# A change to a kernel

A Trainium2 kernel in raw Bass. Each change is traced through the code before it is run; then its result is given, and at the end why.

## The inputs

From the reference program:

~~~python
D_MODEL = 1024
BATCH = 1
SEQ = 512
DEPTH = 1
HG_HEADS = 4
HG_KDIM = 128
HG_VDIM = 128
HG_KWIDTH = HG_HEADS * HG_KDIM
HG_WIDTH = HG_HEADS * HG_VDIM
DA_HEADS = 4
DA_HEAD_DIM = 64
DA_WIDTH = DA_HEADS * 2 * DA_HEAD_DIM
MIX_WIDTH = HG_WIDTH + DA_WIDTH
IN_SIZES = (HG_KWIDTH, HG_KWIDTH, HG_WIDTH, HG_WIDTH, DA_WIDTH, DA_WIDTH, DA_WIDTH)
IN_WIDTH = sum(IN_SIZES)
D_FF = -(-8 * D_MODEL // (3 * 256)) * 256
CHUNK = 64
Q_BLOCK = 128
EPS = 1e-6
N_MOD = 6
HEAD_DIM = 64
NSA_HEADS = 8
NSA_KV_GROUPS = 2
NSA_REP = NSA_HEADS // NSA_KV_GROUPS
SB_HEADS = 8
CMP_BLOCK = 32
CMP_STRIDE = 16
CMP_HIDDEN = 2 * HEAD_DIM
SEL_BLOCK = 64
SEL_TOPK = 8
WINDOW = 512
SEL_Q_CHUNK = 64
D_FF_2 = -(-8 * D_MODEL // (3 * 256)) * 256
RMS_EPS = 1e-6
NEG_INF = -1e30
FORCE_PRIORITY = 1e4
ATTN_SCALE = 1.0 / math.sqrt(HEAD_DIM)
NSA_Q_DIM = NSA_HEADS * HEAD_DIM
NSA_KV_DIM = 6 * NSA_KV_GROUPS * HEAD_DIM
NSA_GATE_DIM = 3 * NSA_HEADS
SB_QKV_DIM = 3 * SB_HEADS * HEAD_DIM
def setup_inputs(seed=0):
    out = dict(first_inputs(seed))
    for name, value in second_inputs(seed + 1).items():
        if name != "x":
            out[name + "_2"] = value
    return out
def setup_inputs(seed=0):
    import zlib
    import numpy as np
    out = dict(_drawn_inputs(seed))
    spreads = {}
    factors = {'b_ada': 4.121,
     'norm1_w': 7.383,
     'hgrn_gnorm_w': 8.0,
     'diff_lambda_q1': 4.001,
     'diff_lambda_k1': 64.0,
     'diff_lambda_q2': 64.0,
     'diff_subln_w': 64.0,
     'norm2_w': 8.0,
     'cmp_pos_k_2': 200.0,
     'cmp_pos_v_2': 23.843,
     'diff_lambda_k2': 8.0}
    for name, (base, spread) in spreads.items():
        noise = np.random.default_rng([zlib.crc32(name.encode()), seed]).standard_normal(out[name].shape)
        drawn = base * np.exp(spread * noise) if base else spread * noise
        out[name] = __import__('jax').numpy.asarray(drawn.astype(out[name].dtype))
    for name, factor in factors.items():
        out[name] = (out[name] * factor).astype(out[name].dtype)
    return out
~~~

## The kernel

This version passes the check below. Parts that the changes do not touch are left out, as marked.

~~~python
import itertools
from contextlib import ExitStack
import concourse.bass as bass
from concourse import mybir
F32 = mybir.dt.float32
F32R = mybir.dt.float32r
I32 = mybir.dt.int32
ALU = mybir.AluOpType
ACT = mybir.ActivationFunctionType
AX_X = mybir.AxisListType.X
ds = bass.ds
P = 128
# ... lines 13 to 15 left out
KT = D // P
F = 2816
FT = F // P
# ... lines 19 to 38 left out
U1, H1, Y1 = 0, 1, 1
FRONT, FSLOTS, MSLOTS = 8, 8, 4
class Phase:
    def __init__(self, name, iters, units, act, dve):
        self.name, self.iters, self.units, self.act, self.dve = name, iters, units, act, dve
# ... lines 44 to 52 left out
    for ph in order:
        ph.u0, ph.a0, ph.d0 = u, a, d
        u, a, d = u + ph.iters * ph.units, a + ph.iters * ph.act, d + ph.iters * ph.dve
    return {ph.name: ph for ph in order}, u
def build(nc, t_in, out):
    PH, UNITS = plan()
    ctx = ExitStack()
    with ctx:
        base = 1280
        here = [base]
        def at(name, shape, dt=F32, where=None):
            n = 4
            for s in shape[1:]:
                n *= s
            off = here[0] if where is None else where
            if where is None:
                here[0] += (n + 31) // 32 * 32
            return nc.alloc_sbuf_tensor_at(name, shape, dt, offset=off)
        res = at("res", [P, KT, T])
        u_at = here[0]
        uh = at("uh", [P, KT, T], F32R)
        ul = at("ul", [P, KT, T], F32R)
        wraw = at("wraw", [P, 2, KT * P])
# ... lines 76 to 95 left out
        r_at = here[0]
        K2 = 4 * T
# ... lines 98 to 107 left out
        mixl = at("mixl", [P, KT, T], F32R, where=r_at + 36 * K2)
        h_at = r_at + 28 * K2
# ... lines 110 to 121 left out
        vd1 = at("vd1", [P, 2, T], where=r_at)
        junk1 = at("junk1", [P, T], where=r_at + 2 * K2)
        clamped = at("clamped", [P, T], where=r_at + 3 * K2)
        hh = at("hh", [P, FT, T], F32R, where=r_at)
        hl = at("hl", [P, FT, T], F32R, where=r_at + FT * K2)
        sg = at("sg", [P, 2, T], where=r_at + 2 * FT * K2)
        hf = at("hf", [P, 2, T], where=r_at + 2 * FT * K2 + 2 * K2)
        qa = at("qa", [P, 4, T], where=r_at)
        kdup = at("kdup", [P, 2, GROUPS, T], where=r_at + 4 * K2)
        qkvb = at("qkvb", [P, 12, T], where=r_at + 8 * K2)
        vsw = at("vsw", [P, 2, T], where=r_at + 20 * K2)
        vbt = at("vbt", [P, 4, T], where=r_at + 22 * K2)
        wct = at("wct", [P, GROUPS, T], where=r_at + 26 * K2)
        mih = at("mih", [P, KT, T], F32R, where=r_at + 28 * K2)
        mil = at("mil", [P, KT, T], F32R, where=r_at + 36 * K2)
        w1c = at("w1c", [P, 2, 16, P], where=r_at + 28 * K2)
        kds = at("kds", [P, 2, GROUPS, T], where=r_at + 36 * K2)
        vswT = at("vswT", [P, 2, T], where=r_at + 40 * K2)
        gateT = at("gateT", [P, T], where=r_at + 42 * K2)
# ... lines 141 to 148 left out
        wt2 = [at(f"wt2_{n}", [P, T], where=w) for n, w in enumerate((s_at + 6 * K2, s_at + 7 * K2, s_at + 8 * K2,
                                                                     n_at + 7 * K2))]
        kp = [at(f"kp{n}", [P, T], where=w) for n, w in enumerate((n_at, n_at + K2, r_at + 26 * K2, r_at + 27 * K2))]
# ... lines 152 to 160 left out
        yh = at("yh", [P, KT, T], F32R, where=r_at)
        yl = at("yl", [P, KT, T], F32R, where=r_at + 8 * K2)
        gs = at("gs", [P, 8, T], where=r_at)
        ms = at("ms", [P, 2, T], where=r_at + 16 * K2)
        yf = at("yf", [P, 2, T], where=r_at + 18 * K2)
        outb = at("outb", [P, NT, D], where=u_at)
        resw = at("resw", [P, 2, T], where=u_at + 8 * K2)
# ... lines 168 to 173 stand in the diff
        rsh = sm[:, 64:96]
        cmx, csm = sm[:, 96:128], sm[:, 128:160]
        okh = cmx
        hb = tiny[:, 48:50]
        lbs, oml = tiny[:, 0:4], tiny[:, 4:8]
# ... lines 179 to 184 left out
        B = [ctx.enter_context(nc.psum_tensor(f"bank{i}", [P, T], F32)) for i in range(8)]
# ... lines 186 to 189 left out
        f_in = [sem(f"f_in{n}") for n in range(FRONT)]
# ... lines 191 to 196 left out
        w_in = [sem("w_in0"), sem("w_in1")]
        w_hi, w_split = sem("w_hi"), sem("w_split")
        unit_done = sem("unit_done")
        drain_a, drain_v = sem("drain_a"), sem("drain_v")
# ... lines 201 to 207 left out
        h_ok, hh_ok, hl_ok = sem("h_ok"), sem("hh_ok"), sem("hl_ok")
# ... lines 209 to 229 left out
        W = {n: t_in[n] for n in ("w_in", "w_out", "w_ffn_gate", "w_ffn_up", "w_ffn_down", "w_in_2", "w_proj_a_2",
# ... lines 231 to 239 left out
                return tile(W["w_in"], TILES[name][i * PH[name].units + c])
# ... lines 241 to 259 left out
        KV_PARTS = (6, 2, 4, 3, 5)
# ... lines 261 to 277 left out
        def closes(m):
            if not 0 <= m < ATT_TILES:
                return None
            pair, br, _ = work(m)
            return pair if m % 3 == 2 and br != 0 else None
        MOD_AFTER = {PH["a1"].u0 + n + 1: [15 + n] for n in range(1, 13)}
# ... lines 284 to 335 left out
        def over(eng, name, body, peel=False, part=None):
            a, b = part or (0, PH[name].iters)
            if peel and a == 0:
                body(0)
                a = 1
            if b == a + 1:
                body(a)
            elif b > a:
                with eng.Fori(a, b) as i:
                    body(i)
# ... lines 346 to 354 left out
        def _(sp):
            def load_unit(ph, i, c):
# ... lines 357 to 359 left out
                sp.wait_ge(w_split, u - 1)
                sp.dma_start(wraw[:, slot, 0:nk * P], src).then_inc(w_in[slot], 16)
            def load_mod(j):
                if j < 16 + MSLOTS:
                    sp.wait_ge(unit_done, FRONT + U1)
# ... lines 365 to 378 left out
            def load_front_unit(n):
                src, nk = unit_source("in1", n // 2, n % 2, sp.snap)
                sp.dma_start(wraw[:, n, :] if n < 2 else fraw[n - 2][:], src).then_inc(f_in[n], 16)
# ... lines 382 to 397 left out
            def gemm(name, tail=None):
                ph = PH[name]
                def body(i):
                    for c in range(ph.units):
                        load_unit(ph, i, c)
                        if isinstance(i, int):
                            load_mods_behind(ph.u0 + i * ph.units + c)
                        if c == 1 and tail and isinstance(i, int) and i == 0:
                            tail()
# ... lines 407 to 445 left out
        def _(g):
# ... lines 447 to 495 left out
            for n, pos in enumerate((POS_K, POS_V)):
# ... lines 497 to 500 left out
                for level, k in enumerate((8, 4, 2, 1)):
# ... lines 502 to 530 left out
        def _(pe):
            def passes(bank, slot, nk, rh, rl, k0, first, last, tiles=None):
                for k in range(nk):
                    if tiles is not None:
                        pe.wait_ge(tiles[0], tiles[1] + k + 1)
                    a = wh[:, slot, k * P:(k + 1) * P]
                    b = wl[:, slot, k * P:(k + 1) * P]
                    nc.tensor.matmul(bank[:], a, rh[:, k0 + k, :], start=(first and k == 0), stop=False)
# ... lines 539 to 574 stand in the diff
                    for c in range(2):
                        slot = take(ph, i, c)
                        pe.wait_ge(drain_v, i * 2 + (ph.d0 + c - 1))
                        first = c == 0 and isinstance(i, int) and i == 0
                        if first:
# ... lines 580 to 601 stand in the diff
                    pe.wait_ge(o_c, k - 1)
                for j in range(NT):
                    mm = nc.tensor.transpose(B[2 + k % 2][:, j * P:(j + 1) * P], resw[:, k % 2, j * P:(j + 1) * P],
                                             ident[:])
                mm.then_inc(o_t, 1)
            def down(name, h_before, tiles_out=False):
                ph = PH[name]
                def body(i):
                    first = isinstance(i, int) and i == 0
                    for t in range(2):
                        pe.wait_ge(drain_v, i * 2 + (ph.d0 + t - 1))
                        if first and t == 0:
                            pe.wait_ge(drain_a, ph.a0)
                        if tiles_out and i:
                            turn_out(2 * i + t - 2)
                        for c, (a, b) in enumerate(DOWN):
                            slot = take(ph, i, 3 * t + c)
                            passes(B[t], slot, b - a, hh, hl, a, c == 0, c == 2,
                                   (hl_ok, h_before + a) if first and t == 0 else None)
                if tiles_out:
                    for i in range(ph.iters):
                        body(i)
                else:
                    over(pe, name, body, peel=True)
# ... lines 626 to 674 left out
            def front_tile(n, k):
# ... lines 676 to 680 left out
                if k == KT - 1:
                    mm.then_inc(unit_done, 1)
            for k in range(KT):
                begun = min(2 * k, FRONT)
                for n in range(begun, min(begun + 2, FRONT)):
                    pe.wait_ge(w_split, n + 1)
# ... lines 687 to 693 left out
            def a1_tiles(x0, x1):
                ph = PH["a1"]
                for n, k in (divmod(x, KT) for x in range(x0, x1)):
                    if k == 0:
                        take(ph, 0, n)
                        pe.wait_ge(drain_a, n + 1 if n < 2 else ph.a0 + n - 1)
# ... lines 700 to 705 left out
                    if k == KT - 1:
                        mm.then_inc(unit_done, 1)
            a1_tiles(0, KT)
            def turn_values(h):
                pe.wait_ge(drain_a, max(FRONT, DRAINED[8 + h]))
# ... lines 711 to 717 left out
            def level_products(p):
# ... lines 719 to 721 left out
                if s_ == 0:
                    pe.wait_ge(drain_a, max(FRONT, DRAINED[h]))
# ... lines 724 to 774 left out
            def da_scores(m):
                h, part = divmod(m, 3)
# ... lines 777 to 780 left out
                if part == 0:
                    pe.wait_ge(drain_a, max(DRAINED[16 + h], DRAINED[20 + h]))
# ... lines 783 to 803 left out
            def da_output(m):
                h, part = divmod(m, 3)
                pe.wait_ge(wt_ok, m + 1)
                if part == 0:
# ... lines 808 to 810 left out
                    else:
                        pe.wait_ge(drain_a, PH["da1"].a0)
# ... lines 813 to 821 left out
            def da_spare(m):
                if m in V_AT:
                    h = V_AT[m]
                    pe.wait_ge(drain_a, DRAINED[24 + h])
# ... lines 826 to 836 left out
            def fill1(m, second):
# ... lines 838 to 840 left out
                if m0 == 0 and not second:
                    take(ph, 0, n)
                    if ph.name == "da1" or n == 0:
                        pe.wait_ge(drain_a, ph.a0 + n)
# ... lines 845 to 849 left out
                rh, rl = (uh, ul) if ph.name == "da1" else (mixh, mixl)
                for k, p in (divmod(x, 3) for x in (range(cut, m1) if second else range(m0, cut))):
                    mm = nc.tensor.matmul(B[1][:], (wl if p == 2 else wh)[:, slot, k * P:(k + 1) * P],
                                          (rl if p == 1 else rh)[:, k, :], start=(k == 0 and p == 0),
                                          stop=(3 * k + p == end - 1))
                if second and m1 == end:
                    mm.then_inc(unit_done, 1)
# ... lines 857 to 866 left out
            def out1_first(t):
                ph = PH["out1a"]
                slot = take(ph, 0, t)
# ... lines 870 to 873 left out
                passes(B[1] if t == 3 else B[t], slot, NT, mixh, mixl, 0, True, False)
# ... lines 875 to 893 left out
            for t in range(KT):
                slot = take(ph, 0, t)
                if t < 3:
                    pe.wait_ge(mx_f, HEADS1 + (3, 4, 2)[t])
                passes(OUT1_BANKS[t], slot, NT, mixh, mixl, NT, t < 3, True, (mx_l, NT) if t == 0 else None)
            norm(1)
# ... lines 900 to 918 stand in the diff
            for n in range(2):
                for jj in range(16):
                    nc.tensor.matmul(B[4 + n][:, 0:GROUPS * NCMP].rearrange("p (g n) -> p g n", g=GROUPS),
                                     w1c[:, n, jj, :],
                                     kds[:, n, :, 2 * jj:2 * jj + CSTRIDE * (NCMP - 1) + 1:CSTRIDE],
# ... lines 924 to 928 left out
            simple("qa2", uh, ul, part=(1, 2))
# ... lines 930 to 937 left out
            def kv_unit(c):
                ph = PH["kv2"]
                slot = take(ph, 0, c)
                pe.wait_ge(drain_a, ph.a0 + c - 1)
                passes(B[(ph.u0 + c) % 2], slot, KT, uh, ul, 0, True, True)
# ... lines 943 to 953 left out
            for i in range(NT):
                for h in range(NSA_H):
                    half = slice(64 * (h % 2), 64 * (h % 2) + 64)
                    col = (i * REP + h // 2) * CPAD
                    mm = nc.tensor.matmul(B[6 + h % 2][:, col:col + CPAD], qa[half, h // 2, i * P:(i + 1) * P],
# ... lines 959 to 961 left out
            pe.wait_ge(drain_a, PH["kv2"].a0 + 2)
# ... lines 963 to 965 left out
            pe.wait_ge(drain_a, PH["kv2"].a0 + 4)
            turn_tile(1)
            def fill(m, second):
# ... lines 969 to 973 left out
                if m0 == 0 and not second:
                    take(ph, 0, n)
                    pe.wait_ge(drain_a, ph.a0 + n)
# ... lines 977 to 981 left out
                if second and m1 == 3 * KT:
                    mm.then_inc(unit_done, 1)
            def pair_scores(m):
                pair, br, parts = work(m)
# ... lines 986 to 1008 left out
            def pair_output(m):
                pair, br, parts = work(m)
                first = m % 3 == 0 and br != 1
                if first and pair:
                    pe.wait_ge(ml_ok, pair)
# ... lines 1014 to 1020 left out
                for i, j in ((i, j) for i in parts for j in range(i + 1)):
                    turned = slice(place(m, i).start + j * P, place(m, i).start + (j + 1) * P)
                    for ab in range(2):
# ... lines 1024 to 1027 left out
                        mm = nc.tensor.matmul(B[0][64 * ab:64 * ab + 64, i * P:(i + 1) * P], v,
                                              wt2[2 * (m % 2) + ab][:, turned],
                                              start=(i == 0 and br is None),
                                              stop=(closes(m) is not None and j == i), skip_group_check=True)
                mm.then_inc(a_pv, 1)
            pe.wait_ge(c_v, 2)
            pe.wait_ge(drain_a, PH["kv2"].a0 + 4)
            for m in range(ATT_TILES + 3):
                if m == NSA_TILES:
                    pe.wait_ge(drain_a, PH["b2"].a0 + 8)
                if m < ATT_TILES:
                    pair_scores(m)
                if m == 0:
                    pe.wait_ge(drain_a, PH["kv2"].a0 + 5)
# ... lines 1042 to 1044 left out
                if m in (NSA_TILES + 1, NSA_TILES + 2):
                    pe.wait_ge(drain_a, PH["b2"].a0 + B2_UNITS)
# ... lines 1047 to 1070 left out
            for i in range(ph.iters):
                for c in range(2):
                    slot = take(ph, i, c)
# ... lines 1074 to 1077 left out
                    passes(B[2 + c], slot, 4, mih, mil, 4 * c, True, True)
            ph = PH["mergeB"]
            for i in range(ph.iters):
                for c in range(4):
                    slot = take(ph, i, c)
                    if c < 2:
                        pe.wait_ge(drain_a, ph.a0 + max(0, 2 * i + c - 1))
                        passes(B[c], slot, KT, uh, ul, 0, True, True)
                    else:
                        pe.wait_ge(drain_v, ph.d0 + 2 * i + c - 3)
                        passes(B[c], slot, 4, mih, mil, 4 * (c - 2), True, True)
            out_proj("out2", yh, yl, (y_l, 0))
            norm(3)
# ... lines 1091 to 1097 stand in the diff
            pe.wait_ge(o_last, 1)
            for j in range(NT):
                mm = nc.tensor.transpose(B[5 + j % 2][:, j * P:(j + 1) * P],
                                         resw[:, (KT - 1) % 2, j * P:(j + 1) * P], ident[:])
            mm.then_inc(o_t, 1)
        @block.scalar
        def _(act):
# ... lines 1105 to 1119 left out
            def norm_u(nu, shift):
                for t in range(KT):
                    act.wait_ge(n_t, KT * (nu - 1) + t + 1)
                    A(uh[:, t, :], tn[:, t % 4], ACT.Identity, bias=shift[:, t:t + 1]).then_inc(n_uh, 1)
            def drain(name, dst, col0, func, part=None):
                ph = PH[name]
                def body(i):
                    for c in range(2):
                        act.wait_ge(unit_done, i * 2 + (ph.u0 + c + 1) + U1)
                        A(dst[:, ds(i * 2 + (col0 + c), 1), :].rearrange("p a t -> p (a t)"),
                          B[(ph.u0 + c) % 2][:], func).then_inc(drain_a, 1)
                over(act, name, body, part=part)
            def residual_squares(name, k, scale=None):
                ph = PH[name]
                for t in range(KT):
                    act.wait_ge(drain_v, ph.d0 + t + 1)
                    square(k, t, SQ_ROOT if scale is None else scale[:, t:t + 1])
                    if scale is not None:
                        raw_square(t)
            def final_squares(k):
                ph = PH["down2"]
                for t in range(KT):
                    act.wait_ge(drain_v, ph.d0 + t + 1)
                    square(k, t)
                    if t < KT - 1:
                        if t >= 2:
                            act.wait_ge(o_t, t - 1)
                        A(resw[:, t % 2], res[:, t, :], ACT.Copy, scale=vt2[:, NORM_F + t:NORM_F + t + 1]).then_inc(o_n, 1)
                    if t:
                        act.wait_ge(o_t, t)
                        A(outb[:, :, (t - 1) * P:t * P], B[2 + (t - 1) % 2][:].rearrange("p (j f) -> p j f", j=NT),
# ... lines 1151 to 1162 stand in the diff
            for k in range(KT):
                act.wait_ge(x_in[k // 2], 16)
                if k >= 4:
                    act.wait_ge(x_add, max(k - 4, 1))
                A(sqf[:, k % 4, :], res[:, k, :], ACT.Square, scale=SQ_ROOT).then_inc(x_sq, 1)
            act.wait_ge(c_row, 1)
            for n in range(2):
                A(scb[:, 0, n * T:(n + 1) * T], B[n][:], ACT.Copy).then_inc(c_wide, 1)
# ... lines 1171 to 1173 left out
            for k in range(KT):
# ... lines 1175 to 1178 left out
                for n in (2 * k, 2 * k + 1):
                    if n < FRONT:
                        act.wait_ge(f_in[n], 16)
                        A(wh[:, n, :] if n < 2 else fh[n - 2][:], wraw[:, n, :] if n < 2 else fraw[n - 2][:],
                          ACT.Copy).then_inc(w_hi, 1)
# ... lines 1184 to 1190 left out
                A(uh[:, k, :], tn[:, k % 4], ACT.Copy).then_inc(n_uh, 1)
            def drain_turned(tile, bank, func):
                A(p1[:, tile, 0:HALF], bank[:, 0:HALF], func)
                A(p1[:, tile, HALF:T], bank[:, HALF:T][:, ::-1], func).then_inc(drain_a, 1)
            def a1_drain(n):
                ph = PH["a1"]
                act.wait_ge(unit_done, ph.u0 + n + 1 + U1)
                tile, bank = TILES["a1"][n], B[(ph.u0 + n) % 2]
                if tile < 12:
                    drain_turned(tile, bank, ACT.Copy)
                else:
                    A(p1[:, tile, :], bank[:], ACT.Silu if tile < 16 else ACT.Copy).then_inc(drain_a, 1)
            def a1_rounded(n):
                u = PH["a1"].u0 + n
                act.wait_ge(w_in[u % 2], 16 * (u // 2 + 1 - FRONT // 2))
                act.wait_ge(w_hi, u)
                A(wh[:, u % 2, :], wraw[:, u % 2, :], ACT.Copy).then_inc(w_hi, 1)
            def pack_keys(p):
# ... lines 1209 to 1216 left out
                A(kpk[:, h % 2, :].rearrange("p (n j i) -> p n j i", j=2, i=m), keys_of(h, m), ACT.Copy).then_inc(g_pack, 1)
            for n, tile in enumerate(TILES["in1"]):
                act.wait_ge(unit_done, PH["in1"].u0 + n + 1 + U1)
                drain_turned(tile, B[n], ACT.Sigmoid if 4 <= tile < 8 else ACT.Copy)
            for t in range(SLOTS + 1):
# ... lines 1222 to 1228 left out
                if t in TURN_V:
                    h = TURN_V[t]
                    act.wait_ge(g_turn, VALUES_TURNED[h])
                    A(p1[:, 8 + h, :], B[3][:], ACT.Copy).then_inc(g_turned, 1)
                if t in TURN_K:
                    h = TURN_K[t]
                    act.wait_ge(g_turn, KEYS_TURNED[h])
                    A(p1[:, 4 + h, 0:3 * P], B[3][:, 0:3 * P], ACT.Copy).then_inc(g_turned, 1)
# ... lines 1237 to 1256 left out
            def da_taken(m):
# ... lines 1258 to 1260 left out
                A(wt1[m % 2][:, 0:span_of(m)], B[2 + m % 2][:, 0:span_of(m)], ACT.Copy).then_inc(wt_ok, 1)
# ... lines 1262 to 1267 left out
            for m in range(DA_TILES_N + 3):
                if m - 1 in HG_AT:
                    h = HG_AT[m - 1]
                    act.wait_ge(mx_f, h + 1)
                    A(mixh[:, h, :], p1[:, 12 + h, :], ACT.Copy).then_inc(mx_h, 1)
                if m >= 5 and m % 3 == 2:
                    h = m // 3 - 1
                    act.wait_ge(pv_ok, 3 * h + 3)
                    A(p1[:, 24 + h, :], B[0][:], ACT.Copy).then_inc(o_kept, 1)
                if m in V_AT:
                    h = V_AT[m]
                    act.wait_ge(v_turn, h + 1)
                    A(vd1[:, h % 2], spare(m)[:], ACT.Copy).then_inc(v_turned, 1)
# ... lines 1281 to 1286 left out
                if m in DA_ENDED and DA_FILL[m][0] is PH["da1"]:
                    n = DA_FILL[m][1]
                    act.wait_ge(unit_done, PH["da1"].u0 + n + 1 + U1)
                    A(p1[:, TILES["da1"][n], :], B[1][:], ACT.Copy).then_inc(drain_a, 1)
# ... lines 1291 to 1299 left out
            for h in range(HEADS1):
                act.wait_ge(mx_f, HEADS1 + h + 1)
                A(mixh[:, HEADS1 + h, :], p1[:, 16 + h, :], ACT.Copy).then_inc(mx_h, 1)
# ... lines 1303 to 1309 left out
            A(scb[:, 1, :], scb[:, 1, :], ACT.Silu).then_inc(c_silu, 1)
            ffn("ff1", 0)
# ... lines 1312 to 1316 left out
            ph = PH["kc2"]
            for c in range(2):
                bank = B[(ph.u0 + c) % 2]
                act.wait_ge(unit_done, ph.u0 + c + 1 + U1)
                for g_ in range(GROUPS):
                    A(kds[0:64, c, g_, :], bank[64 * g_:64 * g_ + 64, :], ACT.Copy)
                    mm = A(kds[64:128, c, g_, 0:T - 1], bank[64 * g_:64 * g_ + 64, 1:T], ACT.Copy)
# ... lines 1324 to 1330 stand in the diff
                  ACT.Gelu_apprx_tanh).then_inc(c_hg, 1)
            act.wait_ge(c_hg, 2)
            for r in range(REP):
                mm = A(hcr[:, :, r, :], hc[:, 1], ACT.Copy)
            mm.then_inc(c_hg, 1)
            drain("qa2", qa, 0, ACT.Copy, part=(1, 2))
            act.wait_ge(c_kv, 1)
            A(kc[:], B[2][:, 0:GROUPS * CPAD].rearrange("p (g n) -> p g n", g=GROUPS), ACT.Copy).then_inc(c_kvc, 1)
            A(vc[:], B[3][:, 0:P].rearrange("p (g d) -> p g d", g=GROUPS), ACT.Copy).then_inc(c_kvc, 1)
            def kv_drain(c):
                ph = PH["kv2"]
                bank, part = B[(ph.u0 + c) % 2], KV_PARTS[c]
                act.wait_ge(unit_done, ph.u0 + c + 1 + U1)
                if part in (2, 4):
                    for g_ in range(GROUPS):
                        for half in range(2):
                            mm = A(kdup[64 * half:64 * half + 64, part // 2 - 1, g_, :],
                                   bank[64 * g_:64 * g_ + 64, :], ACT.Copy)
                elif part in (3, 5):
                    mm = A(vswT[:, part // 2 - 1, :], bank[:], ACT.Copy)
                else:
                    mm = A(gateT[:], bank[:], ACT.Sigmoid)
                mm.then_inc(drain_a, 1)
            def take_tile(n):
                act.wait_ge(v2_turn, n + 1)
                bank = B[2 + n % 2]
                if n == 0:
                    mm = A(gt[:], bank[:].rearrange("p (i c) -> p i c", i=NT)[:, :, 0:24], ACT.Copy)
                else:
                    mm = A(vsw[:, n - 1] if n < 3 else vbt[:, n - 3], bank[:], ACT.Copy)
# ... lines 1361 to 1372 left out
            def fill_drain(m):
# ... lines 1374 to 1377 left out
                act.wait_ge(unit_done, ph.u0 + n + 1 + U1)
                if ph.name == "b2":
                    A(qkvb[:, n, :], B[1][:], ACT.Copy).then_inc(drain_a, 1)
                else:
                    A(gs[:, n // 2 + 4 * (n % 2), :], B[1][:], ACT.Sigmoid).then_inc(drain_a, 1)
            def take_pair(m):
                act.wait_ge(a_pv, m + 1)
                A(mih[:, closes(m), :], B[0][:], ACT.Copy).then_inc(mh_ok, 1)
            def pair_taken(m):
                if m >= 2:
                    act.wait_ge(a_pv, m - 1)
                for ab in range(2):
                    act.wait_ge(a_t, 2 * m + ab + 1)
                    A(wt2[2 * (m % 2) + ab][:, 0:span_of(m)], B[2 + ab][:, 0:span_of(m)],
                      ACT.Copy).then_inc(a_wt, 1)
# ... lines 1393 to 1410 left out
            for m in range(ATT_TILES + 3):
# ... lines 1412 to 1422 left out
                if m == 0:
                    act.wait_ge(c_t, 1)
                    A(wct[:, 0], B[2][:], ACT.Copy)
                    A(wct[:, 1], B[3][:], ACT.Copy).then_inc(c_wt, 1)
                fill_drain(m)
            act.wait_ge(ml_ok, 8)
            for i in range(KT):
                if i >= 4:
                    ph = PH["mergeB"]
                    for c in range(2):
                        act.wait_ge(unit_done, ph.u0 + 4 * (i - 4) + c + 1 + U1)
                        act.wait_ge(y_f, i + Y1)
                        A(ms[:, c], B[c][:], ACT.Sigmoid).then_inc(drain_a, 1)
                act.wait_ge(y_f, i + (Y1 + 1))
                A(yh[:, i, :], yf[:, 0], ACT.Copy).then_inc(y_h, 1)
# ... lines 1438 to 1448 left out
            for j in (1, 3):
                A(outb[:, j, 0:D - P], outb[:, j, 0:D - P], ACT.Copy, scale=rcol[:, j:j + 1]).then_inc(o_row[j], 1)
                A(outb[:, j, D - P:D], B[5 + j % 2][:, j * P:(j + 1) * P], ACT.Copy, scale=rcol[:, j:j + 1]).then_inc(o_row[j], 1)
        @block.vector
        def _(v):
            V = nc.vector
            seq = [0]
            def split(u, slot, landed=None, nk=KT):
                v.wait_ge(w_in[slot], 16 * (u // 2 + 1 - FRONT // 2) if landed is None else landed)
                if isinstance(u, int) and u < FRONT + 2:
                    v.wait_ge(unit_done, u - FRONT + 1 + U1)
                else:
                    v.wait_ge(unit_done, u - 1 + U1)
                n = nk * P
                V.tensor_copy(wh[:, slot, 0:n], wraw[:, slot, 0:n]).then_inc(w_hi, 1)
                v.wait_ge(w_hi, u + 1)
                V.tensor_tensor(wl[:, slot, 0:n], wraw[:, slot, 0:n], wh[:, slot, 0:n].bitcast(F32),
                                ALU.subtract).then_inc(w_split, 1)
# ... lines 1467 to 1469 left out
            def ahead(ph, i, c, nk=KT):
                uc = ph.u0 + c + 1
                landed = None if isinstance(i, int) else i * (8 * ph.units) + 16 * (uc // 2 + 1 - FRONT // 2)
                split(i * ph.units + uc, uc % 2, landed, nk)
            def modulation(j):
                m, t, slot = j // 48, j % 48, j % MSLOTS
                modt, vt = (mod1, vt1) if m == 0 else (mod2, vt2)
                v.wait_ge(ada_in[slot], 16 * ((j - 16) // MSLOTS + 1))
                if j == 48:
                    v.wait_ge(c_silu, 2)
                    v.wait_ge(vec_in, 32)
                V.tensor_tensor_reduce(ada[:, slot, :], ada[:, slot, :], scb[:, m, :], 1.0, vt[:, t:t + 1],
                                       ALU.mult, ALU.add, modt[:, t:t + 1]).then_inc(mod_done, 1)
# ... lines 1483 to 1487 left out
            def front_rest(n):
                v.wait_ge(w_hi, n + 1)
                raw, hi, lo = ((wraw[:, n, :], wh[:, n, :], wl[:, n, :]) if n < 2
                               else (fraw[n - 2][:], fh[n - 2][:], fl[n - 2][:]))
                V.tensor_tensor(lo, raw, hi.bitcast(F32), ALU.subtract).then_inc(w_split, 1)
            def loop(ph, body, part=None):
                a, b = part or (0, ph.iters)
                with v.Fori(a, b) as i:
                    body(i)
            def plain(name, part=None, begun=False):
                ph = PH[name]
                def body(i):
                    for c in range(ph.units):
                        ahead(ph, i, c)
                if begun:
                    for c in range(1, ph.units):
                        ahead(ph, 0, c)
                    part = (1, ph.iters)
                loop(ph, body, part)
            def add_residual(name, gates, skip_last=False):
                ph = PH[name]
                per = ph.units // 2
                def body(i, last=False):
                    for t in range(2):
                        for c in range(per):
                            if not (last and t == 1 and c == per - 1):
                                ahead(ph, i, t * per + c)
                        v.wait_ge(unit_done, i * ph.units + (ph.u0 + (t + 1) * per) + U1)
                        if isinstance(i, int):
                            r, gcol = res[:, 2 * i + t, :], gates[:, 2 * i + t:2 * i + t + 1]
                        else:
                            r = res[:, ds(i * 2 + t, 1), :].rearrange("p a t -> p (a t)")
                            gcol = gates[:, ds(i * 2 + t, 1)]
                        V.scalar_tensor_tensor(r, B[t][:], gcol, r, op0=ALU.mult, op1=ALU.add).then_inc(drain_v, 1)
                if name == "down1":
                    v.wait_ge(mod_done, 48)
                    for i in range(ph.iters):
                        body(i)
                elif not skip_last:
                    loop(ph, body)
                else:
                    with v.Fori(0, ph.iters - 1) as i:
                        body(i)
                    body(ph.iters - 1, last=True)
# ... lines 1532 to 1538 stand in the diff
                    if t < KT:
                        if KT * nu + t >= 4:
                            v.wait_ge(n_ul, KT * nu + t - 3)
                        V.scalar_tensor_tensor(tn[:, t % 4], res[:, t, :], gain[:, nu, t:t + 1], B[7][:],
                                               op0=ALU.mult, op1=ALU.mult).then_inc(n_t, 1)
                    if t:
                        s = t - 1
                        v.wait_ge(n_uh, KT * nu + s + 1)
# ... lines 1547 to 1561 stand in the diff
                    v.wait_ge(hh_ok, i + (base + 1))
# ... lines 1563 to 1574 stand in the diff
                sv[0] += 1
                v.wait_ge(setup_v, sv[0])
            V.memset(tiny[:, 45:46], 0.0).then_inc(drain_v, 2)
            V.memset(tiny[:, 46:47], 0.0).then_inc(h_ok, H1)
            V.memset(tiny[:, 47:48], 0.0).then_inc(y_f, Y1)
# ... lines 1580 to 1608 left out
            def front_columns(k):
                v.wait_ge(c_col, 1)
                for n, t in enumerate((KT + k, k)):
# ... lines 1612 to 1619 left out
            def front_low(k):
                v.wait_ge(n_uh, k + 1)
                V.tensor_tensor(ul[:, k, :], tn[:, k % 4], uh[:, k, :].bitcast(F32), ALU.subtract).then_inc(n_ul, 1)
# ... lines 1623 to 1669 left out
            def split_next(n):
# ... lines 1671 to 1673 left out
                if n + 1 < A1_UNITS:
                    v.wait_ge(unit_done, u - 1 + U1)
                    v.wait_ge(w_hi, u + 1)
                    V.tensor_tensor(wl[:, u % 2, :], wraw[:, u % 2, :], wh[:, u % 2, :].bitcast(F32),
                                    ALU.subtract).then_inc(w_split, 1)
# ... lines 1679 to 1682 left out
            def forget(h):
                fk, f = p1[:, 4 + h, :], fd[:, h, 0:T]
                v.wait_ge(drain_a, DRAINED[4 + h])
# ... lines 1686 to 1830 left out
            def hg_gated(h, bank):
                v.wait_ge(mx_t, h + 1)
                v.wait_ge(drain_a, DRAINED[15])
# ... lines 1834 to 1839 left out
            def mix_rest(h):
                v.wait_ge(mx_h, h + 1)
                V.tensor_tensor(mixl[:, h, :], p1[:, 12 + h, :], mixh[:, h, :].bitcast(F32),
                                ALU.subtract).then_inc(mx_l, 1)
            def add_out1(ph, t, bank):
                v.wait_ge(unit_done, ph.u0 + t + 1 + U1)
# ... lines 1846 to 1853 left out
            for m in range(DA_TILES_N + 3):
# ... lines 1855 to 1878 left out
                if m in DA_BEGUN:
                    ph, n = DA_FILL[m][0:2]
                    if ph is PH["da1"] and n < 5:
                        split(ph.u0 + n + 1, (ph.u0 + n + 1) % 2)
                    else:
                        split_out1("out1a", 0 if ph is PH["da1"] else n + 1)
# ... lines 1885 to 1905 left out
            for t in range(KT):
                if t + 1 < KT:
                    split_out1("out1", t + 1)
                else:
                    split(PH["ff1"].u0, PH["ff1"].u0 % 2)
# ... lines 1911 to 1914 left out
            split(PH["ff1"].u0 + 1, (PH["ff1"].u0 + 1) % 2)
            norm_rstd(1)
            norm_u(1, mod1[:, 24:32])
            ffn("ff1", 0)
# ... lines 1919 to 1924 left out
            add_residual("down1", mod1[:, 40:48])
            split(PH["kc2"].u0 + 1, (PH["kc2"].u0 + 1) % 2)
            norm_rstd(2)
            norm_u(2, mod2[:, 0:8])
            def raw_rows(tiles):
# ... lines 1930 to 1939 stand in the diff
            V.tensor_copy(w2c[:, 1, :], w2c[:, 0, :]).then_inc(c_hb, 1)
            v.wait_ge(r_rstd, 1)
            raw_rows((0, 1))
            ahead(PH["qa2"], 0, 1)
            for n in range(2):
# ... lines 1945 to 1949 left out
            ahead(PH["qa2"], 1, 0)
            raw_rows((2, 3, 4))
            ahead(PH["qa2"], 1, 1)
            raw_rows((5, 6, 7))
            ahead(PH["kv2"], 0, 0)
            ahead(PH["kv2"], 0, 1)
# ... lines 1956 to 1966 left out
            V.tensor_tensor(z3, z3, cmx.unsqueeze(2).broadcast_to([P, 32, CPAD]), ALU.subtract).then_inc(c_v, 1)
            ahead(PH["kv2"], 0, 2)
# ... lines 1969 to 1976 left out
            ahead(PH["kv2"], 0, 3)
# ... lines 1978 to 1983 left out
            ahead(PH["kv2"], 0, 4)
            def rest_of_pair(pair):
                v.wait_ge(mh_ok, pair + 1)
                V.tensor_tensor(mil[:, pair, :], B[0][:], mih[:, pair, :].bitcast(F32),
                                ALU.subtract).then_inc(ml_ok, 1)
# ... lines 1989 to 2020 left out
            def pair_weights(m):
                pair, br, parts = work(m)
# ... lines 2023 to 2077 left out
            def y_rest(i):
                v.wait_ge(y_h, i + 1)
                V.tensor_tensor(yl[:, i, :], yf[:, 0], yh[:, i, :].bitcast(F32), ALU.subtract).then_inc(y_l, 1)
            unit_after(PH["mergeA"], 0, 0)
            rest_of_pair(7)
            for i in range(KT):
# ... lines 2084 to 2089 left out
                for b in range(2):
                    if ph.name == "mergeB":
                        v.wait_ge(drain_a, ph.a0 + 2 * j + b + 1)
                    v.wait_ge(unit_done, ph.u0 + ph.units * j + ph.units - 2 + b + 1 + U1)
# ... lines 2094 to 2171 left out
~~~

## The check

Each version is built for the chip and then run in the instruction-level simulator with its race detector on. The run must end, and the outputs must be finite and agree with the reference within bounds. A version can fail by a data race, a semaphore race, a deadlock, NaN or inf, wrong values, a read of memory that it has not written, or a refusal by the build. The simulator fills memory that was never written with NaN and refuses most reads of bytes that still belong to an earlier tile. The race detector takes semaphore waits and drains, with what follows from them, as order. Queue order serves between TensorE's matmuls and transposes, except in the row-tile case below; on another engine it does not order a compute instruction's write after an earlier compute instruction's read, whatever the distance. It also counts as data races, when nothing orders them, two engines on one PSUM bank and 32-partition quadrant, reads included; two matmuls from different row tiles of one tiling mode into one bank and quadrant; and two Pool instructions in which different Q7 cores both read or both write the same 16 partitions, the cores being counted from each operand's start partition. A wait on an engine's compute instruction covers its earlier compute instructions. Most reads of SBUF or PSUM bytes last written under another tensor's name are refused, padding included.

## Change 1, to the kernel above

~~~diff
--- before.py
+++ after.py
@@ -168,6 +168,9 @@
         sqr = at("sqr", [P, 2, T], where=s_at + 5 * K2)
         ssr = at("ssr", [P, T], where=s_at + 7 * K2)
         wfs = at("wfs", [P, KT], where=s_at + 4 * K2)
+        x_at = [r_at + 16 * K2, r_at, r_at + 28 * K2]
+        wxh = [at(f"wxh{n}", [P, KT * P], F32R, where=w) for n, w in enumerate(x_at)]
+        wxl = [at(f"wxl{n}", [P, KT * P], F32R, where=w + 2 * K2) for n, w in enumerate(x_at)]
         sm = at("sm", [P, 160], where=s_at + 9 * K2)
         mxs, nmx, sums, rcs = sm[:, 0:8], sm[:, 8:16], sm[:, 16:24], sm[:, 24:32]
         ssh = sm[:, 32:64]
@@ -539,36 +542,53 @@
                     nc.tensor.matmul(bank[:], a, rl[:, k0 + k, :], start=False, stop=False)
                     mm = nc.tensor.matmul(bank[:], b, rh[:, k0 + k, :], start=False, stop=(last and k == nk - 1))
                 mm.then_inc(unit_done, 1)
-            def passes_both(banks, slots, rh, rl, n_before):
-                for k in range(KT):
+            def passes_three(ph, n, n_before):
+                slots = take(ph, 0, 0), take(ph, 0, 1)
+                banks = B[ph.u0 % 2], B[(ph.u0 + 1) % 2]
+                def pair(k):
                     pe.wait_ge(n_uh, n_before + k + 1)
                     for bank, slot in zip(banks, slots):
                         a = wh[:, slot, k * P:(k + 1) * P]
                         b = wl[:, slot, k * P:(k + 1) * P]
-                        nc.tensor.matmul(bank[:], a, rh[:, k, :], start=(k == 0), stop=False)
-                        nc.tensor.matmul(bank[:], b, rh[:, k, :], start=False, stop=False)
+                        nc.tensor.matmul(bank[:], a, uh[:, k, :], start=(k == 0), stop=False)
+                        nc.tensor.matmul(bank[:], b, uh[:, k, :], start=False, stop=False)
                     pe.wait_ge(n_ul, n_before + k + 1)
                     for bank, slot in zip(banks, slots):
                         a = wh[:, slot, k * P:(k + 1) * P]
-                        mm = nc.tensor.matmul(bank[:], a, rl[:, k, :], start=False, stop=(k == KT - 1))
+                        mm = nc.tensor.matmul(bank[:], a, ul[:, k, :], start=False, stop=(k == KT - 1))
                         if k == KT - 1:
                             mm.then_inc(unit_done, 1)
+                def third(k):
+                    if k == 0:
+                        pe.wait_ge(w_split, ph.u0 + 3)
+                    a, b = wxh[n][:, k * P:(k + 1) * P], wxl[n][:, k * P:(k + 1) * P]
+                    nc.tensor.matmul(B[2][:], a, uh[:, k, :], start=(k == 0), stop=False)
+                    nc.tensor.matmul(B[2][:], a, ul[:, k, :], start=False, stop=False)
+                    mm = nc.tensor.matmul(B[2][:], b, uh[:, k, :], start=False, stop=(k == KT - 1))
+                    if k == KT - 1:
+                        mm.then_inc(unit_done, 1)
+                pair(0)
+                pair(1)
+                third(0)
+                third(1)
+                for k in (2, 3):
+                    pair(k)
+                    third(k)
+                for k in range(4, KT):
+                    pair(k)
+                for k in range(4, KT):
+                    third(k)
             def take(ph, i, c):
                 pe.wait_ge(w_split, i * ph.units + (ph.u0 + c + 1))
                 return (ph.u0 + c) % 2
-            def simple(name, rh, rl, n_before=None, part=None):
+            def simple(name, rh, rl, part=None):
                 ph = PH[name]
                 def body(i):
-                    if n_before is not None and isinstance(i, int) and i == 0:
-                        slots = take(ph, 0, 0), take(ph, 0, 1)
-                        pe.wait_ge(drain_a, ph.a0)
-                        passes_both((B[ph.u0 % 2], B[(ph.u0 + 1) % 2]), slots, rh, rl, n_before)
-                    else:
-                        for c in range(2):
-                            slot = take(ph, i, c)
-                            pe.wait_ge(drain_a, i * 2 + (ph.a0 + c - 1))
-                            passes(B[(ph.u0 + c) % 2], slot, KT, rh, rl, 0, True, True)
-                over(pe, name, body, peel=n_before is not None, part=part)
+                    for c in range(2):
+                        slot = take(ph, i, c)
+                        pe.wait_ge(drain_a, i * 2 + (ph.a0 + c - 1))
+                        passes(B[(ph.u0 + c) % 2], slot, KT, rh, rl, 0, True, True)
+                over(pe, name, body, part=part)
             def out_proj(name, rh, rl, ready):
                 ph = PH[name]
                 def body(i):
@@ -580,22 +600,22 @@
                             pe.wait_ge(drain_a, ph.a0)
                         passes(B[c], slot, KT, rh, rl, 0, True, True, ready if first else None)
                 over(pe, name, body, peel=True)
-            def ffn(name, n_before, h0):
+            def ffn(name, n, n_before, h0):
                 ph = PH[name]
+                def up(i):
+                    slot = take(ph, i, 1)
+                    pe.wait_ge(h_ok, i + h0)
+                    passes(B[1], slot, KT, uh, ul, 0, True, True)
                 def body(i):
-                    if isinstance(i, int) and i == 0:
-                        slots = take(ph, 0, 0), take(ph, 0, 1)
-                        pe.wait_ge(drain_a, ph.a0)
-                        pe.wait_ge(h_ok, h0)
-                        passes_both((B[0], B[1]), slots, uh, ul, n_before)
-                    else:
-                        slot = take(ph, i, 0)
-                        pe.wait_ge(drain_a, i + ph.a0)
-                        passes(B[0], slot, KT, uh, ul, 0, True, True)
-                        slot = take(ph, i, 1)
-                        pe.wait_ge(h_ok, i + h0)
-                        passes(B[1], slot, KT, uh, ul, 0, True, True)
-                over(pe, name, body, peel=True)
+                    slot = take(ph, i, 0)
+                    pe.wait_ge(drain_a, i + ph.a0)
+                    passes(B[0], slot, KT, uh, ul, 0, True, True)
+                    up(i)
+                pe.wait_ge(drain_a, ph.a0)
+                pe.wait_ge(h_ok, h0)
+                passes_three(ph, n, n_before)
+                up(1)
+                over(pe, name, body, part=(2, ph.iters))
             def turn_out(k):
                 pe.wait_ge(o_n, k + 1)
                 if k >= 2:
@@ -900,19 +920,20 @@
             keep_busy(2, B[2])
             spread(B[7], rcol, n_col, 1, n_rstd)
             keep_busy(5, B[2])
-            ffn("ff1", KT, H1)
+            ffn("ff1", 0, KT, H1)
             down("down1", 0)
             norm(2)
             keep_busy(2, B[2])
             spread(B[7], rcol, n_col, 2, n_rstd)
             keep_busy(6, B[2])
-            simple("kc2", uh, ul, 2 * KT)
+            pe.wait_ge(drain_a, PH["kc2"].a0)
+            passes_three(PH["kc2"], 1, 2 * KT)
             pe.wait_ge(ssr_ok, 7)
             for j in range(NT):
                 mm = nc.tensor.matmul(B[6][:, j:j + 1], ssr[:, j * P:(j + 1) * P], ones[:, 0:1], start=(j == 0),
                                       stop=(j == NT - 1), skip_group_check=True)
             mm.then_inc(r_sum, 1)
-            simple("qa2", uh, ul, part=(0, 1))
+            passes(B[3], take(PH["qa2"], 0, 1), KT, uh, ul, 0, True, True)
             spread(B[6], rcolr, r_col, 1, r_rstd)
             pe.wait_ge(c_in, 64)
             pe.wait_ge(drain_a, PH["kc2"].a0 + 2)
@@ -1091,7 +1112,7 @@
             keep_busy(2, B[2])
             spread(B[7], rcol, n_col, 3, n_rstd)
             keep_busy(6, B[2])
-            ffn("ff2", 3 * KT, H1 + FT)
+            ffn("ff2", 2, 3 * KT, H1 + FT)
             down("down2", FT, tiles_out=True)
             turn_out(KT - 2)
             norm(4)
@@ -1151,12 +1172,14 @@
                           ACT.Copy).then_inc(o_c, 1)
             def ffn(name, base):
                 ph = PH[name]
-                def body(i):
+                def body(i, bank=B[0]):
                     act.wait_ge(unit_done, i * 2 + (ph.u0 + 1) + U1)
-                    A(sg[:, 0], B[0][:], ACT.Silu).then_inc(drain_a, 1)
+                    A(sg[:, 0], bank[:], ACT.Silu).then_inc(drain_a, 1)
                     act.wait_ge(h_ok, i + (base + H1 + 1))
                     A(hh[:, ds(i, 1), :].rearrange("p a t -> p (a t)"), hf[:, 0], ACT.Copy).then_inc(hh_ok, 1)
-                over(act, name, body)
+                body(0)
+                body(1, B[2])
+                over(act, name, body, part=(2, ph.iters))
             act.wait_ge(vec_in, 16)
             A(vt1[:, C_COLS:C_COLS + KT], vt1[:, C_COLS:C_COLS + KT], ACT.Silu).then_inc(c_silu, 1)
             nc.scalar.preload_act_table(ACT.Sqrt)
@@ -1324,7 +1347,9 @@
                 mm.then_inc(drain_a, 1)
             act.wait_ge(r_sum, 1)
             A(stdr, B[6][:, 0:NT], ACT.Sqrt, bias=epst).then_inc(r_std, 1)
-            drain("qa2", qa, 0, ACT.Copy, part=(0, 1))
+            for c in range(2):
+                act.wait_ge(unit_done, PH["qa2"].u0 + c + 1 + U1)
+                A(qa[:, c, :], B[2 + c][:], ACT.Copy).then_inc(drain_a, 1)
             for n in range(2):
                 act.wait_ge(c_hx, n + 1)
                 A(hc[:, n, :, 0:NCMP], hx[:, n].rearrange("p (g n) -> p g n", g=GROUPS),
@@ -1532,7 +1557,15 @@
             def norm_rstd(k):
                 v.wait_ge(n_std, k)
                 V.reciprocal(rcol, std).then_inc(n_col, 1)
+            def third_hi(u, n):
+                v.wait_ge(w_in[u % 2], 16 * (u // 2 + 1 - FRONT // 2))
+                V.tensor_copy(wxh[n][:], wraw[:, u % 2, :]).then_inc(w_hi, 1)
+            def third_lo(u, n):
+                v.wait_ge(w_hi, u + 1)
+                V.tensor_tensor(wxl[n][:], wraw[:, u % 2, :], wxh[n][:].bitcast(F32), ALU.subtract).then_inc(w_split, 1)
             def norm_u(nu, shift):
+                u = PH[("ff1", "kc2", "ff2")[nu - 1]].u0 + 2
+                third_hi(u, nu - 1)
                 v.wait_ge(gain_ok, nu)
                 v.wait_ge(n_rstd, nu)
                 for t in range(KT + 1):
@@ -1547,15 +1580,18 @@
                         V.scalar_tensor_tensor(ul[:, s, :], tn[:, s % 4], shift[:, s:s + 1],
                                                uh[:, s, :].bitcast(F32), op0=ALU.add,
                                                op1=ALU.subtract).then_inc(n_ul, 1)
+                    if t == 2:
+                        third_lo(u, nu - 1)
             def gains(nu, modt, vt, norm_row, sc_col):
                 V.scalar_tensor_tensor(gain[:, nu, :], modt[:, sc_col:sc_col + 8], 1.0,
                                        vt[:, norm_row:norm_row + 8], op0=ALU.add, op1=ALU.mult).then_inc(gain_ok, 1)
             def ffn(name, base):
                 ph = PH[name]
-                def body(i, begun=False):
-                    if not begun:
+                def body(i, begun=0):
+                    if begun < 1:
                         ahead(ph, i, 0)
-                    ahead(ph, i, 1)
+                    if begun < 2:
+                        ahead(ph, i, 1)
                     v.wait_ge(unit_done, i * 2 + (ph.u0 + 2) + U1)
                     v.wait_ge(drain_a, i + (ph.a0 + 1))
                     V.tensor_tensor(hf[:, 0], sg[:, 0], B[1][:], ALU.mult).then_inc(h_ok, 1)
@@ -1563,12 +1599,16 @@
                     V.tensor_tensor(hl[:, ds(i, 1), :].rearrange("p a t -> p (a t)"), hf[:, 0],
                                     hh[:, ds(i, 1), :].rearrange("p a t -> p (a t)").bitcast(F32),
                                     ALU.subtract).then_inc(hl_ok, 1)
-                body(0, begun=True)
+                ahead(ph, 1, 0)
+                body(0, begun=2)
+                for j in MOD_AFTER.get(ph.u0 + 2, ()):
+                    modulation(j)
+                body(1, begun=1)
                 if name == "ff1":
-                    for i in range(1, ph.iters):
+                    for i in range(2, ph.iters):
                         body(i)
                 else:
-                    loop(ph, body, (1, ph.iters))
+                    loop(ph, body, (2, ph.iters))
             sv = [0]
             def link(ins):
                 ins.then_inc(setup_v, 1)
@@ -1930,10 +1970,9 @@
                 for t in tiles:
                     V.scalar_tensor_tensor(res[:, t, :], res[:, t, :], wf[:, t:t + 1], B[6][:],
                                            op0=ALU.mult, op1=ALU.mult).then_inc(n_res, 1)
-            ahead(PH["kc2"], 0, 1)
+            ahead(PH["qa2"], 0, 0)
             v.wait_ge(r_std, 1)
             V.reciprocal(rcolr, stdr).then_inc(r_col, 1)
-            ahead(PH["qa2"], 0, 0)
             V.memset(hc[:], 0.0).then_inc(c_hb, 1)
             v.wait_ge(c_hb, 1)
             v.wait_ge(c_in, 64)
~~~

### Trace

1. Hunks in order.
- SBUF: three `wxh`/`wxl` pairs, 2·K2 (4096 B) for each tensor, at K2 offsets 16, 0 and 28 of the `r_at` area.
- PE: `passes_both` becomes `passes_three(ph, n, n_before)`, which adds a third unit into B[2] from `wxh`/`wxl`. `simple` loses its peeled trip.
- PE `ffn`: `passes_three`, then `up(1)`, then a loop from 2.
- PE kc2/qa2: qa2's unit 0 becomes the third unit, and its unit 1 goes to B[3]. ff2 uses n=2.
- ACT `ffn`: body(1) reads B[2]. The first qa2 drain reads B[2], B[3].
- DVE: `third_hi`/`third_lo` inside `norm_u`; `ffn` bodies 0 and 1 reshaped, with a `modulation` call between them; one `ahead` before kc2's reciprocal removed.

2. Buffer n=0 covers K2 offsets 16 to 20, which are `hh` tiles 16 to 19. Could `hh` overwrite it early? ACT writes `hh` 16 in iteration 16, behind `unit_done` far past u0+3, and the last third matmul increments `unit_done` to u0+3. `wxl` is written after `wait_ge(w_hi, u + 1)`, and PE waits `w_split` ≥ u0+3 before reading. Both names are written before they are read. This closes.

3. Buffer n=1 covers `qa[0:4]`. ACT's write to `qa[:, 0]` waits `unit_done` ≥ qa2.u0+1, which is the third's last matmul, so PE is finished reading. DVE's read of `wxh1` precedes `w_split`, which PE awaited. Before this, `hh` was read by down1, and `add_residual` waited on those units. Buffer n=2 lies over `hl` tiles 6 to 9, first rewritten in iteration 6, long after the third. Earlier `mih` reads end in the merges, before norm 3's statistics. Both close.

4. Staging counts. Third unit u = u0+2: `third_hi` raises `w_hi` to u+1, `third_lo` waits for exactly that and raises `w_split` to u+1. No other `w_hi` increment falls between them. Unit u0+3 is then split by `ahead(ph, 1, 0)`, waiting `unit_done` ≥ u0+2, so slot (u0+1)%2 is free. For u0+4, the wait is u0+3. The loader's `w_split` ≥ u-1 still counts every unit. Could DVE block before the pairs complete? `norm_u` finishes all of `n_uh`/`n_ul` without needing unit u0+2. No cycle appears.

5. kc2 and qa2 banks. B[2] was already written by `keep_busy(6, B[2])` just before, so its old readers are ordered. B[2] and B[3] are later rewritten for kc and vc; `simple("qa2", part=(1, 2))` with i=1, c=1 waits `drain_a` ≥ a0+2, meaning both drains are complete. The removed `ahead(PH["kc2"], 0, 1)` was the split of qa2.u0, now done by the third path; `ahead(PH["qa2"], 0, 0)` still splits qa2.u0+1, and PE's `take(PH["qa2"], 0, 1)` waits for it. Closed.

6. Bank choice inside `passes_three`. The old ffn call named `(B[0], B[1])`. The new one has `banks = B[ph.u0 % 2], B[(ph.u0 + 1) % 2]`. ACT body(0) has default `bank=B[0]`, and DVE multiplies `B[1][:]`. Those match only if u0 is even. Is it even for both ff1 and ff2?

7. Units from ff1.u0 to ff2.u0, using `u + ph.iters * ph.units`, which shows no padding:
- ff1: 22 × 2 = 44.
- down1: 4 trips × 2 × 3 chunks = 24.
- kc2: 2. qa2: 4.
- kv2: KV_PARTS has 5 entries, and `ahead(PH["kv2"], 0, 0)` to `(…, 4)` agree: 5.
- b2: 12, filling `qkvb` with 12 tiles (3·512/128).
- the gate phase drained into `gs`, index `n // 2 + 4 * (n % 2)`: 8.
- mergeA: 4 × 2 = 8. mergeB: 4 × 4 = 16. out2: 4 × 2 = 8.
The sum is 131, an odd number, because of kv2. So ff1.u0 and ff2.u0 have opposite parity, and one of them is odd. The body of the phase table is left out, but these counts follow from the printed loops and buffer shapes.

8. Which one? in1, a1 and da1 together cover the 28 tiles of `w_in` (8 + 14 + 6). out1a and out1 each cover 8 output tiles with half of the contraction. That puts ff1.u0 at 44 and kc2.u0 at 112, both even. Then ff2.u0 is 175, odd. kc2 is unaffected in any case, since its drain uses `B[(ph.u0 + c) % 2]`.

9. ff2 by hand, u0=175. `banks` = B[1], B[0]. Unit 175 (gate) accumulates in B[1], unit 176 (up) in B[0]. At k=7, after `n_ul`, PE issues the closing matmul into B[1], raising `unit_done` to 176, then the closing matmul into B[0], raising it to 177. ACT body(0) waits `unit_done` ≥ u0+1 = 176 and executes `A(sg[:, 0], B[0][:], ACT.Silu)`. Does any wait hold ACT until B[0]'s last matmul? None: 176 comes from the B[1] matmul, and the B[0] matmul is issued later. ACT reads B[0] while PE still writes that bank on the same partitions. The Trainium skill's PSUM page says that a TensorE write meeting a ScalarE read on one bank and quadrant is a collision, which hardware does not arbitrate.

10. Even without the collision, Silu would be applied to the up product and multiplied by the gate in B[1], so values would be wrong too. The second trip is sound: the third is in B[2], ACT reads it at u0+3, and `up(1)` writes B[1] after `h_ok`.

11. Weighing: buffers, staging counts and qa2 banks hold. The parity-dependent banks leave the ScalarE read of B[0] unordered with the last TensorE write into it on every schedule, in ff2. The race detector should report this before the output comparison. The remaining doubt is the unprinted phase table. The forecast is a data race on a PSUM bank.

Verdict before the run: it fails with a data race (chance of passing: 9 in 100).

### Result

The version failed with a data race.

~~~text
PsumBankConflict: PSUM bank conflict (core 0): Activation READ(bank0) and the earlier PE WRITE(bank0) both use PSUM bank 0, partitions 0-31, and nothing orders them: the earlier instruction is PE instruction #4958 and engine Activation is only synchronized with PE instructions through #4957.
Prior Instruction I-5537 :  PE Matmult out=[dt.float32@bank0_set:[[512, 128], [1, 512]]] in=[dt.float32r@ul_51_set+3584:[[4096, 128], [1, 512]], dt.float32r@wh_53_set+896:[[2048, 128], [1, 128]]] start_tensor_calc=False stop_tensor_calc=True tile_size=(128, 128) tile_position=(0, 0)  update:S[unit_done]++1
Current Instruction I-7476 : ACT Activation wait:S[unit_done]>=176 out=[dt.float32@sg_117_set:[[1024, 128], [1, 512]]] in=[dt.float32@bank0_set:[[512, 128], [1, 512]], 0, 1, 0] func=ActivationFunctionType.Silu  update:S[drain_a]++1
~~~

## Trying a fix

Steps 6, 8 and 9 found this. `unit_done` >= 176 is ff2.u0 + 1 with u0 = 175; PE #4958 is the up unit's closing matmul into bank 0. Banks must be supplied by each caller, fixed for `ffn` and by parity for kc2, matching their readers.

~~~diff
--- before.py
+++ after.py
@@ -543,7 +543,6 @@
                     mm = nc.tensor.matmul(bank[:], b, rh[:, k0 + k, :], start=False, stop=(last and k == nk - 1))
                 mm.then_inc(unit_done, 1)
-            def passes_three(ph, n, n_before):
+            def passes_three(ph, n, n_before, banks):
                 slots = take(ph, 0, 0), take(ph, 0, 1)
-                banks = B[ph.u0 % 2], B[(ph.u0 + 1) % 2]
                 def pair(k):
                     pe.wait_ge(n_uh, n_before + k + 1)
@@ -614,5 +613,5 @@
                 pe.wait_ge(drain_a, ph.a0)
                 pe.wait_ge(h_ok, h0)
-                passes_three(ph, n, n_before)
+                passes_three(ph, n, n_before, (B[0], B[1]))
                 up(1)
                 over(pe, name, body, part=(2, ph.iters))
@@ -928,5 +927,5 @@
             keep_busy(6, B[2])
             pe.wait_ge(drain_a, PH["kc2"].a0)
-            passes_three(PH["kc2"], 1, 2 * KT)
+            passes_three(PH["kc2"], 1, 2 * KT, (B[PH["kc2"].u0 % 2], B[(PH["kc2"].u0 + 1) % 2]))
             pe.wait_ge(ssr_ok, 7)
             for j in range(NT):
~~~

In ff2 the gate unit now ends in B[0] at count 176 and the up unit in B[1] at 177, which are the counts ACT and DVE await. Weight slots keep their parity. ff1 and kc2 keep their banks, and no count or space changes. The remaining risk is a fault after ff2's first trip, such as the shortened loops or buffer 2 over `hl`; these recount cleanly, so a pass is likely. Chance of passing: 88 in 100.

The patched version passed the check.

The run confirms that no race is left and that the outputs agree in the simulator; the patched version was not run on a chip. The patch cures the fault and gives up no overlap. "Banks must be supplied by each caller" is too strong: by step 8's count, which rests on left-out lines, kc2 starts even, so a fixed `B[0], B[1]` in the helper would serve it too. That ff1 keeps its banks rests on the same count; kc2 keeps its own whatever its parity, since its call passes the same two expressions that the helper had.

## Why change 1 failed

The check and the Trainium skill's PSUM page agree on the rule: a TensorE write and a ScalarE read on one bank and quadrant need an order between them. Before the change, `passes_both((B[0], B[1]), ...)` put the gate in `B[0]` whatever the parity.

A chip would be harmed too: the PSUM page says such an overlap raises an error and corrupts the read. Without an overlap, the swapped gate and up would still give wrong values (not run).

The trace in hindsight. The forecast was right. Step 6 decided it by asking whether `ph.u0` is even against the fixed `B[0]` drain, and step 9 carried it to the exact pair that the message names; both hold. One sentence of step 4 is false as worded: `norm_u` does need unit u0+2, since it opens with `third_hi`, whose `w_in` wait holds DVE until that unit's weights have landed. The step's conclusion stands, because the loader's wait for that unit, `w_split` ≥ u0+1, is met by the split of unit u0, and the verdict does not rest on it.

The sum in step 7 recounts to 131, and 44 + 131 = 175 agrees with the message. Steps 7 and 8 rested on the left-out phase table, with unit counts inferred from loops and buffer shapes; the message settles `ff2` at 175, while 44 for `ff1` is not confirmed directly. Step 10's wrong values were not run; the patched version no longer has that swap. Its pass also supports the closures of steps 2 to 5, under the simulator's check.

To carry over. When a helper shared by several phases begins to derive its PSUM banks from unit parity, compute that parity for each caller and compare it with the banks that the draining engines name literally.
